# A change to a kernel

A Trainium2 kernel in Tile. Each change is traced through the code before it is run; then its result is given, and at the end why.

## The inputs

From the reference program:

~~~python
D_MODEL = 1024
BATCH = 1
SEQ = 128
DEPTH = 2
DEC_BATCH = 1
DEC_SEQ = 512
PAST_LEN = 128
GRID_W = 64
HEAD_DIM = 64
H_A = 8
KVH_A = 2
H_B = 4
H_C = 4
WINDOW = 128
BLOCK = 128
NA_ROWS = 8
NA_COLS = 16
ROPE_BASE = 10000.0
N_EXPERTS = 16
CAPACITY_FACTOR = 2
D_FF = 1024
LN_EPS = 1e-6
kernel_name = "hybrid_diffusion_parallel_heads_step"
F32 = jnp.float32
_drawn_inputs = setup_inputs
def setup_inputs(seed: int = 0) -> dict:
    key = jax.random.key(seed)
    ks = jax.random.split(key, 26)
    beta = (8 * DEPTH) ** -0.25
    d_in = sum(_split_sizes())
    nrm = lambda k, shape, s=1.0: jax.random.normal(k, shape, F32) * s
    dec0 = jnp.asarray(np.log(-np.log(1.0 - 2.0 ** (-5.0 - np.arange(H_C)))), F32)
    return {
        "x_prompt": nrm(ks[0], (BATCH, SEQ, D_MODEL)),
        "x_sample": nrm(ks[1], (DEC_BATCH, DEC_SEQ, D_MODEL)),
        "cache_attn_a_k": nrm(ks[2], (DEC_BATCH, DEPTH, PAST_LEN, KVH_A, HEAD_DIM)),
        "cache_attn_a_v": nrm(ks[3], (DEC_BATCH, DEPTH, PAST_LEN, KVH_A, HEAD_DIM)),
        "cache_attn_b_k": nrm(ks[4], (DEC_BATCH, DEPTH, PAST_LEN, H_B, HEAD_DIM)),
        "cache_attn_b_v": nrm(ks[5], (DEC_BATCH, DEPTH, PAST_LEN, H_B, HEAD_DIM)),
        "state_ret": nrm(ks[6], (DEC_BATCH, DEPTH, 2, H_C, HEAD_DIM, HEAD_DIM)),
        "c": nrm(ks[7], (DEC_BATCH, D_MODEL)),
        "c_ctx": nrm(ks[8], (D_MODEL,)),
        "w_ada": nrm(ks[9], (DEPTH, D_MODEL, 6 * D_MODEL), 0.5 * D_MODEL ** -0.5),
        "b_ada": nrm(ks[10], (DEPTH, 6 * D_MODEL), 0.01),
        "w_in": nrm(ks[11], (DEPTH, D_MODEL, d_in), D_MODEL ** -0.5),
        "w_out": nrm(ks[12], (DEPTH, D_MODEL, D_MODEL), beta * D_MODEL ** -0.5),
        "attn_sink": nrm(ks[13], (DEPTH, H_A), 0.5),
        "na_rpb": nrm(ks[14], (DEPTH, H_B, 2 * NA_ROWS - 1, 2 * NA_COLS - 1), 0.5),
        "ret_decay": jnp.broadcast_to(dec0, (DEPTH, 2, H_C)) + nrm(ks[15], (DEPTH, 2, H_C), 0.05),
        "ret_gn": 1.0 + nrm(ks[16], (DEPTH, H_C * HEAD_DIM), 0.02),
        "ln1_g": 1.0 + nrm(ks[17], (DEPTH, D_MODEL), 0.02),
        "ln1_b": nrm(ks[18], (DEPTH, D_MODEL), 0.01),
        "ln2_g": 1.0 + nrm(ks[19], (DEPTH, D_MODEL), 0.02),
        "ln2_b": nrm(ks[20], (DEPTH, D_MODEL), 0.01),
        "w_router": nrm(ks[21], (DEPTH, D_MODEL, N_EXPERTS), D_MODEL ** -0.5),
        "w_gate_up": nrm(ks[22], (DEPTH, N_EXPERTS, D_MODEL, 2 * D_FF), D_MODEL ** -0.5),
        "w_down": nrm(ks[23], (DEPTH, N_EXPERTS, D_FF, D_MODEL), beta * D_FF ** -0.5),
    }
def setup_inputs(seed=0):
    import zlib
    import numpy as np
    out = dict(_drawn_inputs(seed))
    spreads = {}
    factors = {'cache_attn_a_k': 8.0,
     'cache_attn_a_v': 8.0,
     'cache_attn_b_k': 64.0,
     'cache_attn_b_v': 64.0,
     'state_ret': 5.184,
     'attn_sink': 32.542,
     'na_rpb': 64.0,
     'ret_gn': 52.068,
     'ln1_b': 2.695}
    for name, (base, spread) in spreads.items():
        noise = np.random.default_rng([zlib.crc32(name.encode()), seed]).standard_normal(out[name].shape)
        drawn = base * np.exp(spread * noise) if base else spread * noise
        out[name] = __import__('jax').numpy.asarray(drawn.astype(out[name].dtype))
    for name, factor in factors.items():
        out[name] = (out[name] * factor).astype(out[name].dtype)
    return out
~~~

## The kernel

This version passes the check below. Parts that the changes do not touch are left out, as marked.

~~~python
import math
from contextlib import ExitStack
import numpy as np
import concourse.bass as bass
import concourse.tile as tile
from concourse import mybir
from concourse.bass import IndirectOffsetOnAxis
from concourse._compat import with_exitstack
F32 = mybir.dt.float32
F32R = mybir.dt.float32r
I32 = mybir.dt.int32
U32 = mybir.dt.uint32
AF = mybir.ActivationFunctionType
ALU = mybir.AluOpType
AX = mybir.AxisListType
DEPTH = 2
DM = 1024
NLAT = 512
NCTX = 128
NTOK = NLAT + NCTX
NT = NTOK // 128
HD = 64
NE = 16
CAPL = 64
CAPC = 16
CAP = CAPL + CAPC
ALPHA = (2 * DEPTH) ** 0.25
EPS = 1e-6
NEG = -1e30
GRID_W = 64
ROWS = 8
C_ID, C_SEL, C_N, C_REV, C_OFF, C_END = 0, 128, 136, 138, 266, 267
T_COS, T_SIN, T_M1, T_M2 = 0, 512, 1024, 1536
E_SUM = 9
KL = 9
KF = 4
NX = 2
GC = 1
ZL = 5
PO = 4
PT_ = 4
ZA = 1
AV = 2
EM = 1
EA = 4
LF = 2
SL = 2
SP_ = 4
MA = "00110011"
KS = 0
KE = [4, 4, 4, 5, 5, 5, 6, 6, 6]
RA = 2
RB = 1
RC = 1
RD = 2
WB = 1
OR1 = ["C0", "C1", "L0", "H0", "C2", "L1", "H1", "S0", "C3", "L2", "H2", "T0", "S1", "C4", "L3", "H3", "T1", "S2", "L4", "H4", "T2", "T3", "S3", "T4", "S4"]
OR2 = ["C0", "C1", "L0", "C2", "L1", "C3", "L2", "C4", "L3", "L4"]
RS = 0
XG = 0
PG = 0
YK = 2
RX = 2
PA = "ap"
PQ = "ap"
ST = 1
YO = 3
YS = 1
PR = "ro"
PGS = "gs"
NR = 1
WG = 1
WO = "0101"
PZ = "orz"
PY = "oz"
PI = 2
NQ = 2
YT = [8, 8, 8, 8, 3]
W1 = 1
ZS = 0
BG = [1, 1, 1, 1, 1, 1, 1, 1, 1, 2, 1, 2, 1, 2, 1, 1, 1, 1, 1, 1, 1, 1, 1, 1, 1, 1, 1, 1, 1, 1, 1, 1, 1, 1, 1, 1, 1, 1, 1, 1, 1, 1, 1, 1, 1, 1, 1, 1]
RZ = 0
WF = 1
NG = 0
SPN = 1
RE = 1
WN = 4
NI = 1
IP = 1
IN = "12355"
IW = 1
SQ = "S"
IE = "GG"
AA = 1
QG = 0
XF = 2
WK = 0
MF = "VAVAVVVV"
MC = "VVVVGGGG"
CN = 1
WS = 0
GA = 2
CP = 0
NB = 0
P2 = "ABACA"
CA = 0
TD = 1
PB = "ABABA"
SG = "0"
HG = "10000"
N_SLOTS = 25
KO = 1
MP = 2
TA = 5
TX = (1, 0)
AH_P = 1
KP = 2
KQ = 5
TX_ = 2
TK = 256
WP = 2
GP = 4
class Slots:
    def __init__(self, pool, n):
        self.pool, self.free_, self.n = pool, list(range(n)), 0
        self.of = {}
    def get(self, dt=F32, what="t"):
        i = self.free_.pop(0)
        self.n += 1
        t = self.pool.tile([128, 2048], dt, tag=f"s{i}", name=f"{what}_{self.n}")
        self.of[id(t)] = (i, t)
        return t
    def again(self, t, dt, what):
        self.free_.insert(0, self.of.pop(id(t))[0])
        return self.get(dt, what)
    def free(self, *ts):
        for t in ts:
            self.free_.append(self.of.pop(id(t))[0])
class Halves:
    def __init__(self, sl):
        self.sl, self.spare, self.of, self.hold = sl, {}, {}, False
    def get(self, dt=F32, what="h"):
        if self.spare.get(dt):
            t, i = self.spare[dt].pop(0)
        else:
            t, i = self.sl.get(dt, what), 0
            self.spare.setdefault(dt, []).append((t, 1))
        v = t[:, 1024 * i:1024 * i + 1024]
        self.of[id(v)] = (v, t, i, dt)
        return v
    def free(self, *vs):
        for v in vs:
            _, t, i, dt = self.of.pop(id(v))
            other = [x for x in self.spare.get(dt, []) if x[0] is t]
            if other and not self.hold:
                self.spare[dt].remove(other[0])
                self.sl.free(t)
            else:
                self.spare.setdefault(dt, []).append((t, i))
    def release(self):
        self.hold = False
        for dt, v in self.spare.items():
            for t, _ in [x for x in v if x[1] == 0]:
                if (t, 1) in [(y[0], y[1]) for y in v if y[0] is t]:
                    v[:] = [x for x in v if x[0] is not t]
                    self.sl.free(t)
class Ahead:
    def __init__(self, sl, ld):
        self.sl, self.ld, self.todo, self.have, self.spare, self.n, self.first = sl, ld, [], [], None, 0, None
    def add(self, aps):
        self.todo += aps
    def load(self):
        t = self.sl.get(F32, "w")
        if self.n > 0:
            self.n -= 1
            self.first(t, self.todo.pop(0))
        else:
            self.ld(t, self.todo.pop(0))
        self.have.append(t)
    def fill(self, n, keep):
        while self.todo and len(self.have) < n and len(self.sl.free_) > keep:
            self.load()
    def next(self):
        if not self.have:
            self.load()
        return self.have.pop(0)
def drain(g):
    while True:
        try:
            next(g)
        except StopIteration as r:
            return r.value
def run_all(order, **gens):
    while gens:
        for g in order:
            if g in gens:
                try:
                    next(gens[g])
                except StopIteration:
                    del gens[g]
                else:
                    yield
@with_exitstack
def hybrid_backbone_kernel(ctx: ExitStack, tc: tile.TileContext, a: dict):
    nc = tc.nc
    PS = bass.MemoryType.PSUM
    fx = ctx.enter_context(tc.tile_pool(name="fx", bufs=1))
    sm = ctx.enter_context(tc.tile_pool(name="sm", bufs=2))
    slp = ctx.enter_context(tc.tile_pool(name="slp", bufs=1))
    ps = ctx.enter_context(tc.tile_pool(name="ps", bufs=2, space=PS))
    dr = ctx.enter_context(tc.tile_pool(name="dr", bufs=1, space=bass.MemoryType.DRAM))
    sl = Slots(slp, N_SLOTS)
    hf = Halves(sl)
    def psA():
        return ps.tile([128, 512], F32, tag="A", name="pA", bufs=4)
    def psB():
        return ps.tile([128, 512], F32, tag="B", name="pB", bufs=2)
    def psC():
        return ps.tile([128, 512], F32, tag="C", name="pC", bufs=2)
    pieces, wslots, m0, m1 = {}, [], [], []
    def open_work():
        wslots[:] = [sl.get(F32, "work") for _ in range(2)]
        v = [x[:, 512 * i:512 * i + 512] for x in wslots for i in range(4)]
        pieces.update({"w": v[0:4], "wr": v[4:6], "wt": v[6:8]})
    def less_work():
        sl.free(wslots.pop())
        v = pieces["w"]
        pieces.update({"w": v[0:2], "wt": v[2:4]})
    def close_work():
        sl.free(*wslots)
        pieces.clear()
    def work(tag="w"):
        p = pieces[tag].pop(0)
        pieces[tag].append(p)
        return p
    V, S, G, T = nc.vector, nc.scalar, nc.gpsimd, nc.tensor
    queue = [nc.sync]
    def ld(out, in_):
        return queue[0].dma_start(out, in_)
    st = nc.sync.dma_start
    def f32(x):
        return x.bitcast(F32)
    ahead = Ahead(sl, ld)
    def ahead_layer(l):
        ahead.add([a["win"][l, ci] for ci in (2, 0, 1, 3, 4, 5, 8, 7, 6, 9)])
        ahead.add([a["wout"][l, k // 2, k % 2] for k in range(4)])
        for e in range(NE + 1):
            if e < NE:
                ahead.add([a["wgu"][l, e, 128 * ko:128 * ko + 128] for ko in range(8)])
            if e > 0:
                ahead.add([a["wdn"][l, e - 1, k] for k in range(4)])
# ... lines 252 to 279 left out
    lo_op, hi_op = [], []
    def split(hi, lo, src, parts=1, E=V):
        w = src.shape[-1] // parts
        for i in range(parts):
            s = (Ellipsis, slice(w * i, w * i + w)) if parts > 1 else (Ellipsis,)
            hi_op[:] = [S.activation(hi[s], src[s], AF.Copy)]
            lo_op[:] = [E.tensor_tensor(lo[s], src[s], f32(hi[s]), op=ALU.subtract)]
    def mm3(out, lh, ll, rh, rl, first, last):
        T.matmul(out, lh, rh, start=first, stop=False)
        T.matmul(out, lh, rl, start=False, stop=False)
        T.matmul(out, ll, rh, start=False, stop=last)
    def mm3x2(pairs):
        for x, y, first, last in ((0, 0, True, False), (0, 1, False, False), (1, 0, False, True)):
            for out, lh, ll, rh, rl in pairs:
                T.matmul(out, (lh, ll)[x], (rh, rl)[y], start=first, stop=last)
    def copy(i, out, in_):
        if i % 2:
            V.tensor_copy(out, in_)
        else:
            S.activation(out, in_, AF.Copy)
    cst = fx.tile([128, C_END], F32, name="cst")
    ld(cst, a["cst"])
    ident = cst[:, C_ID:C_ID + 128]
    par = fx.tile([128, 40], F32, name="par")
    ld(par, a["par"])
    sink = par[:, 0:16].rearrange("p (l h) -> p l h", l=2)
    cT = fx.tile([128, 16], F32, name="cT")
    ld(cT, a["cT"])
    cE = fx.tile([128, 41], F32, name="cE")
    V.memset(cE, math.e)
    aff2 = [fx.tile([128, 32], F32, name=f"aff{i}") for i in range(2)]
    for i in range(2):
        V.memset(aff2[i], 0.0)
    selc = fx.tile([32, 2, 32], F32, name="selc")
    V.memset(selc, 0.0)
    half = fx.tile([128, 8], F32, name="half")
    V.memset(half, -0.5)
    def expo(out, x, n):
        return G.tensor_tensor(out, cE[:x.shape[0], :n], x, op=ALU.pow)
    pool_last, dve_last = [], []
    def rsqrt(out, var, n, name):
        v = sm.tile([128, n], F32, name=name, tag=name)
        dve_last[:] = [V.tensor_scalar(v, var, EPS, None, op0=ALU.add).ins]
        pool_last[:] = [G.tensor_tensor(out, v, half[:, :n], op=ALU.pow).ins]
# ... lines 324 to 328 left out
    V.tensor_scalar(mexp, mexp, 1.0, None, op0=ALU.add)
    V.reciprocal(mexp, mexp)
    mst = fx.tile([128, 8, 32], F32, name="mst")
    V.memset(mst, 0.0)
    V.tensor_mul(mst[:, :, 0:2], cT.rearrange("p (k c) -> p k c", c=2), mexp.rearrange("p (k c) -> p k c", c=2))
    mrow = [dr.tile([2, 12, 512], F32, name=f"mrow{l}") for l in range(DEPTH)]
    znd = [dr.tile([NTOK, DM], F32, name=f"znd{l}") for l in range(DEPTH)]
    acc = [dr.tile([NTOK, DM], F32, name=f"acc{l}") for l in range(DEPTH)]
    xres = dr.tile([NTOK, DM], F32, name="xres")
    decR = dr.tile([2, 20, 128], F32, name="decR")
    decT = dr.tile([2, 4, 256], F32, name="decT")
    dcy = {}
    def decays():
        lg = fx.tile([128, 24], F32, name="lg")
# ... lines 343 to 348 left out
        E = fx.tile([128, 2, 20], F32, name="E")
# ... lines 350 to 352 left out
        gp = fx.tile([128, 16], F32, name="gp")
# ... lines 354 to 359 left out
        ET = work()[0:40, 0:128]
# ... lines 361 to 368 left out
    def decay_tables(l):
        DT = m0[0][:, 0:512].rearrange("p (h i) -> p h i", h=4)
        rev = work()
        src = bass.AP(tensor=decT.tensor, offset=decT.offset + l * 1024,
                      ap=[[1, 128], [256, 4], [1, 128]])
# ... lines 374 to 388 left out
    def turn_rows(mb, r):
        pt = psC()
        for cc in range(4):
            T.matmul(pt[:, 8 * cc:8 * cc + 8], mb[r, 128 * cc:128 * cc + 128], cst[r, C_SEL:C_SEL + 8],
                     start=True, stop=True)
        return pt[:, 0:32].rearrange("p (cc g c) -> p cc g c", cc=4, g=4)
    def ada_first(l):
        m = modT[l] = fx.tile([128, 4, 4, 2], F32, name="modT", tag="modT")
# ... lines 397 to 423 left out
    def ada(l, qs):
        for q in qs:
# ... lines 426 to 445 left out
            if q == 1:
                mod2[l] = fx.tile([128, 2, 2, 4, 2], F32, name="mod2", tag="mod2")
# ... lines 448 to 452 left out
    def sh1(l, ko, c):
        return modT[l][:, ko % 4, ko // 4, c:c + 1]
    def sc1(l, ko, c):
        return modT[l][:, ko % 4, 2 + ko // 4, c:c + 1]
    def mrow_b(l, c, j, out):
        n, m = out.shape
        ld(out, bass.AP(tensor=mrow[l].tensor, offset=mrow[l].offset + (c * 12 + j) * 512,
                        ap=[[0, n], [1, m]]))
    def in_row_b(ap, out):
        n = out.shape[0]
        ld(out, bass.AP(tensor=ap.tensor, offset=ap.offset, ap=[[0, n], [1, ap.shape[-1]]]))
    class HT:
        pass
    def alloc_hT():
        h = HT()
        h.hi = [sl.get(F32R, "hhi") for _ in range(2)]
        h.lo = [sl.get(F32R, "hlo") for _ in range(2)]
        h.cx = sl.get(F32R, "hcx")
        return h
    def modulate(e, x, scale, shift):
        if e == "A":
            S.activation(x, x, AF.Identity, scale=scale, bias=shift)
        else:
            (G if e == "G" else V).tensor_scalar(x, x, scale, shift, op0=ALU.mult, op1=ALU.add)
# ... lines 477 to 480 left out
        for kk in range(2):
# ... lines 482 to 506 left out
    def ln_stats(z):
        bs = sm.tile([128, 2, 6], F32, name="bs", tag="bs")
# ... lines 509 to 514 left out
        mv = sm.tile([128, 2], F32, name="mv", tag="mv")
        V.bn_aggr(mv, bs.rearrange("p a b -> p (a b)"))
        rs = sm.tile([128, 1], F32, name="rs1", tag="rs1")
        rsqrt(rs, mv[:, 1:2], 1, "rsv1")
        nm = sm.tile([128, 1], F32, name="nmr", tag="nmr")
        (G if NG else V).tensor_scalar(nm, mv[:, 0:1], rs, -1.0, op0=ALU.mult, op1=ALU.mult)
        return rs, nm
    def hT_tile(h, t, xn, GB):
        c = 1 if t == 4 else 0
        for kk in range(2):
            E = G if HG[t] in ("3", str(kk + 1)) else V
# ... lines 526 to 546 left out
    def hl(h, ko):
        kk, j = divmod(ko, 4)
        return h.hi[kk][:, 512 * j:512 * j + 512], h.lo[kk][:, 512 * j:512 * j + 512]
    def hc(h, ko):
        return h.cx[:, 128 * ko:128 * ko + 128], h.cx[:, 1024 + 128 * ko:1024 + 128 * ko + 128]
    def wchunk(l, ci):
        return weights(AH_P, KP, WP)
    def lat_cols_(h, w, s):
        p = psA()
        for ko in range(8):
            o = 256 * ko + 128 * s
            hi, lo = hl(h, ko)
            mm3(p, w[0][:, o:o + 128], w[1][:, o:o + 128], hi, lo, ko == 0, ko == 7)
            if ko % YK == YK - 1:
                yield
        return p
    def lat_toks(h, w, t):
        p = psA()
        for ko in range(8):
            o = 256 * ko
            hi, lo = hl(h, ko)
            mm3(p[:, 0:256], hi[:, 128 * t:128 * t + 128], lo[:, 128 * t:128 * t + 128],
                w[0][:, o:o + 256], w[1][:, o:o + 256], ko == 0, ko == 7)
            if ko % (2 * YK) == 2 * YK - 1:
                yield
        return p
    def ctx_toks_(h, w, p=None):
        p = p or psA()
        for ko in range(8):
            o = 256 * ko
            hi, lo = hc(h, ko)
            mm3(p[:, 0:256], hi, lo, w[0][:, o:o + 256], w[1][:, o:o + 256], ko == 0, ko == 7)
            if ko % (2 * YK) == 2 * YK - 1:
                yield
        return p
    def ctx_T(tok, n):
        p = psC()
        for j in range(n):
            T.transpose(p[:, 128 * j:128 * j + 128], tok[:, 128 * j:128 * j + 128], ident)
        return p[:, 0:128 * n]
    A_POS = [[0, 1, 3], [0, 1, 2, 3], [1, 2, 3, 4], [2, 3, 4]]
    shuf = [(i + 16) % 32 for i in range(32)]
    def rope(t0, tab):
        t1 = work()
        V.stream_shuffle(out=t1, in_=t0, mask=shuf)
        G.tensor_tensor(t0, t0, tab[:, T_COS:T_COS + 512], op=ALU.mult)
        V.tensor_mul(t1, t1, tab[:, T_SIN:T_SIN + 512])
        V.tensor_add(t0, t0, t1)
    def first_w(l):
        return weights(AH_P, KP, SP_, E=G if l and SG == '1' else V)
# ... lines 597 to 632 left out
    def mixer(l, h, A, bg):
        n_steps = [0]
        def step():
            for _ in range(BG[n_steps[0]] if l == 0 else 1):
                next(bg, None)
            n_steps[0] += 1
        def lat_cols(w, s):
            return lat_cols_(h, w, s)
        def ctx_toks(w):
            return ctx_toks_(h, w)
        cs4 = sl.get(F32R, "cs")
        catA = sl.get(F32, "catA")
        def rows(j):
            return slice(64 * (j % 2), 64 * (j % 2) + 64)
        def soft_prep(mx, n, sk):
            if sk is not None:
                V.tensor_max(mx, mx, sk)
            nm = sm.tile([128, n], F32, name="nm", tag="nm", bufs=4)
            V.tensor_scalar(nm, mx, -1.0, None, op0=ALU.mult)
            es = None
            if sk is not None:
                es = sm.tile([128, n], F32, name="es", tag="es", bufs=4)
                V.tensor_add(es, sk, nm)
                S.activation(es, es, AF.Exp)
            return nm, es
        def soft_den(den, es):
            if es is not None:
                V.tensor_add(den, den, es)
            V.reciprocal(den, den)
        def ctx_attn(qh, ql, kh, kl, nh, sk, s):
# ... lines 663 to 665 left out
            mx = sm.tile([128, nh], F32, name="mx", tag="mx", bufs=4)
            V.tensor_reduce(mx, p[:, 0:128 * nh].rearrange("p (j k) -> p j k", j=nh), axis=AX.X, op=ALU.max)
            nm, es = soft_prep(mx, nh, sk)
            den = sm.tile([128, nh], F32, name="den", tag="den", bufs=4)
# ... lines 670 to 679 left out
        def turn_probs(s, W, PT):
            for i in range(2):
                o = (s.shape[-1] // 2) * i
                pt = psC()
                for b in range(W // 128):
                    T.transpose(pt[:, 128 * b:128 * b + 128], s[:, o + 128 * b:o + 128 * b + 128], ident)
                copy(i, PT[:, W * i:W * i + W], pt[:, 0:W])
        def normed(po, nh, den):
            V.reciprocal(den, den)
            tok = work("wt")
            V.tensor_tensor(tok[:, 0:64 * nh].rearrange("p (j d) -> p j d", j=nh),
                            po[:, 0:64 * nh].rearrange("p (j d) -> p j d", j=nh),
                            den[:, :, None].to_broadcast([128, nh, 64]), op=ALU.mult)
            return ctx_T(tok, nh // 2)
# ... lines 694 to 715 left out
        def ctxA():
# ... lines 717 to 719 left out
            for kv in range(2):
# ... lines 721 to 725 left out
                PT = wa[:, 1024 + 512 * kv:1536 + 512 * kv]
# ... lines 727 to 735 left out
        def attnA():
# ... lines 737 to 741 left out
            def scores(qb, j):
                pos = A_POS[qb]
                W = 128 * len(pos)
                mask = (tab[:, M1 + 128:M1 + 512], tab[:, M1:M1 + 512], tab[:, M2:M2 + 512], tab[:, M2:M2 + 384])[qb]
                if j == 0:
                    qbs[qb] = (psA(), sm.tile([128, 8], F32, name="denA", tag="denA"))
                den = qbs[qb][1]
                s = hf.get(F32, "sA")
                mx = sm.tile([128, 2], F32, name="mx", tag="mx2", bufs=4)
# ... lines 751 to 772 left out
            def values(qb, j, s):
                pos = A_POS[qb]
                n = len(pos)
                W = 128 * n
                po, den = qbs[qb]
                PT = hf.get(F32, "PTA")
# ... lines 779 to 795 left out
        def staged(units, scores, values):
            prev = None
            for u in units:
                s = scores(*u)
                yield
                if prev is not None:
                    yield from values(*prev)
                prev = (*u, s)
            yield from values(*prev)
        B = {}
# ... lines 806 to 868 left out
        def attnB():
            qB, kB, vB = B["qB"], B["kB"], B["vB"]
            vv = vB[:, 0:1280].rearrange("p (b d) -> p b d", b=5)
            KB = [(0, 1), (1, 2), (2, 3), (0, 3)]
            ns = {}
            def scores(n, aa):
                if aa == 0:
                    ns[n] = (psA(), sm.tile([128, 4], F32, name="denB", tag="denB"))
# ... lines 877 to 880 left out
                mx = sm.tile([128, 2], F32, name="mx", tag="mx2", bufs=4)
# ... lines 882 to 903 left out
            def values(n, aa, s):
                kb = (KB[n][0], KB[n][1], 4)
                po, den = ns[n]
                PT = hf.get(F32, "PTB")
# ... lines 908 to 946 left out
        C = {}
        def projC():
# ... lines 949 to 962 left out
            for aa in range(2):
                p = yield from lat_cols(w, aa)
                S.activation(qk[:, 1024 + 512 * aa:1536 + 512 * aa], p, AF.Copy, scale=0.125)
                step()
                yield
            p = yield from ctx_toks(w)
            sl.free(*w)
            S.activation(vcx[:, 1792:2048], p[:, 0:256], AF.Copy, scale=0.125)
            V.tensor_copy(vcx[:, 1536:1792], ctx_T(vcx[:, 1792:2048], 2))
            w = wchunk(l, 6)
            for aa in range(2):
                p = yield from lat_cols(w, aa)
                S.activation(qk[:, 512 * aa:512 * aa + 512], p, AF.Copy)
                step()
                yield
            p = yield from ctx_toks(w)
            sl.free(*w)
            tok = work()
            S.activation(tok[:, 0:256], p[:, 0:256], AF.Copy)
            V.tensor_copy(vcx[:, 1280:1536], ctx_T(tok, 2))
        def projG():
# ... lines 984 to 1000 left out
        def states():
# ... lines 1002 to 1015 left out
            for t in (0, 3, 1, 2, 4):
                if t < 4:
                    pt = psC()
                    for aa in range(2):
                        T.transpose(pt[:, 128 * aa:128 * aa + 128],
                                    kC[:, 512 * aa + 128 * t:512 * aa + 128 * t + 128], ident)
                    kt = work()
                    S.activation(kt[:, 0:256], pt[:, 0:256], AF.Copy)
                else:
                    kt = cxC[:, 512:768]
# ... lines 1026 to 1028 left out
                for d in range(2):
                    z = E[:, l, 8:12] if d == 0 else E[:, l, 4:8]
                    V.tensor_tensor(vzv[:, :, d, :], v4, z[:, :, None].to_broadcast([128, 4, 64]), op=ALU.mult)
                pk = psA()
                for aa in range(2):
# ... lines 1034 to 1054 left out
        def retention(t, cs):
            qC, vcx, gC, Sv, DT, xi = (C[k] for k in ("qk", "vcx", "g", "Sv", "DT", "xi"))
            kC, vC, cxC = qC[:, 1024:2048], vcx[:, 0:1280], vcx[:, 1280:2048]
            def qk(j, x):
                r, aa = rows(j), j // 2
                if t < 4:
                    return (qC if x == 0 else kC)[r, 512 * aa + 128 * t:512 * aa + 128 * t + 128]
                return cxC[r, 256 * x + 128 * aa:256 * x + 128 * aa + 128]
            AT = work("wr")
# ... lines 1064 to 1073 left out
            if t < 4:
                o = 1024 + 512 * (t % 2)
                qx = m0[0][:, o:o + 512]
                V.tensor_tensor(qx.rearrange("p (a d i) -> p a d i", a=2, d=2),
                                qC[:, 0:1024].rearrange("p (a i) -> p a i", a=2)[:, :, None, 128 * t:128 * t + 128]
                                .to_broadcast([128, 2, 2, 128]), xi, op=ALU.mult)
            yield
            po = psA()
            for aa in range(2):
# ... lines 1083 to 1087 left out
                for hh in range(2):
                    o = 128 * aa + 64 * hh
                    T.matmul(po[:, o:o + 64], ATv[:, aa, hh, :], vC[:, 256 * t + o:256 * t + o + 64],
                             start=(t == 4), stop=(t == 4 or hh == 1))
            p4 = po[:, 0:256].rearrange("p (h e) -> p h e", h=4)
            mu = sm.tile([128, 4], F32, name="mu", tag="mu")
# ... lines 1094 to 1097 left out
            s4 = dd[:, 256:512].rearrange("p (h e) -> p h e", h=4)
            V.tensor_tensor(d4, p4, mu[:, :, None].to_broadcast([128, 4, 64]), op=ALU.subtract)
            S.activation(dd[:, 256:512], dd[:, 0:256], AF.Square)
            var = sm.tile([128, 4], F32, name="var", tag="var")
            V.tensor_reduce(var, s4, axis=AX.X, op=ALU.add)
            V.tensor_scalar(var, var, 1.0 / HD, None, op0=ALU.mult)
            rs = sm.tile([128, 4], F32, name="rs", tag="rs")
            rsqrt(rs, var, 4, "rsv")
            V.tensor_tensor(d4, d4, rs[:, :, None].to_broadcast([128, 4, 64]), op=ALU.mult)
            V.tensor_mul(dd[:, 0:256], dd[:, 0:256], gC[:, 256 * t:256 * t + 256])
            yield
            split(cs[:, 768:1024], cs[:, 1792:2048], ctx_T(dd, 2))
        def prep():
            W = G if WG else V
# ... lines 1112 to 1114 left out
            lnT = fx.tile([128, 2, 8], F32, name="lnT", tag="lnT")
            ld(lnT, a["ln1T"][l].rearrange("p (x k) -> p x k", x=2))
            GB1 = fx.tile([128, 2, 2, 8], F32, name="GB1", tag="GB1")
            m2 = mod2[l].rearrange("p x g cc c -> p x c (g cc)")
            W.tensor_tensor(GB1, m2[:, 1:2].to_broadcast([128, 2, 2, 8]),
                            lnT[:, :, None, :].to_broadcast([128, 2, 2, 8]), op=ALU.mult)
            W.tensor_tensor(GB1[:, 1], GB1[:, 1], m2[:, 0], op=ALU.add)
            wrG = m1[0][:, 0:512].rearrange("p (x c k e) -> p x c k e", x=2, c=2, k=8)
            for x in range(2):
                for c in range(2):
                    W.tensor_tensor(wrG[:, x, c], wr, GB1[:, x, c][:, :, None].to_broadcast([128, 8, 16]),
                                    op=ALU.mult)
            ones = m1[0][:, 1792:1920]
# ... lines 1128 to 1132 left out
            V.tensor_reduce(wsum.rearrange("p x c e -> p (x c) e"),
                            pw.rearrange("p (y k e) -> p y e k", y=4, k=8), axis=AX.X, op=ALU.add)
            R.update(GB1=GB1, wrG=wrG, wsum=wsum)
            yield
        R = {}
        def projection():
            yield from projC()
            yield from run_all(PGS, g=projG(), s=states())
            for _ in bg:
                yield
            yield from prep()
            for t in range(NR):
                css[t] = sl.get(F32R, "cs")
                yield from retention(t, css[t])
# ... lines 1147 to 1151 left out
        def gates(n):
            g = hf.get(F32, "g1")
            for c in range(2):
                mrow_b(l, c, 4 + n, g[:, 512 * c:512 * c + 512])
            return g
        g1 = [gates(0)]
        m1_, GB1, wrG, wsum = m1[0], R["GB1"], R["wrG"], R["wsum"]
        lgs = m1[0][:, 1920:2000]
        affT = m1_[0:32, 512:896]
# ... lines 1161 to 1163 left out
        TT = m1[0][0:64, 1536:1600].rearrange("p (x n) -> p x n", x=2)
        RR = m1[0][0:64, 1600:1664].rearrange("p (x n) -> p x n", x=2)
        def topk(w, other, k, vals, ids, off):
            n = w.shape[0]
            ix = fx.tile([32, CAPL], U32, name="ix", tag="ix")[0:n]
            for r in range(k // 8):
                s = slice(8 * r, 8 * r + 8)
                V.max(vals[:, s], w)
                if r < k // 8 - 1:
                    V.match_replace(other, vals[:, s], w, -1.0)
                V.max_index(ix[:, s], vals[:, s], w)
                w, other = other, w
            V.tensor_scalar(ids, ix[:, 0:k], off, None, op0=ALU.add)
        zs, bss, started = [], [], set()
        def out_mm(t, w, p, kos):
            cs = css[t]
            for ko in kos:
                wh, wl = w[ko // 4]
                o = 512 * (ko % 4)
                mm3(p, cs[:, 128 * ko:128 * ko + 128], cs[:, 1024 + 128 * ko:1152 + 128 * ko],
                    wh[:, o:o + 512], wl[:, o:o + 512], ko == 0, ko == 7)
# ... lines 1185 to 1201 left out
        pe_last, act_last = [], []
        def z_T(t, kk):
            p = psC()
            z = zs[t]
            for j in range(4):
                mm = T.transpose(p[:, 128 * j:128 * j + 128], z[:, 512 * kk + 128 * j:512 * kk + 128 * j + 128], ident)
            if PI > 1:
                pe_last[:] = [mm.ins]
            hT = work()
            S.activation(hT, p, AF.Copy)
            yield
            pl = psB()
            for j in range(4):
                mm = T.matmul(pl[:, 0:16], hT[:, 128 * j:128 * j + 128], wrG[:, 0, t // 4, 4 * kk + j, :],
                              start=(j == 0), stop=(j == 3))
            pe_last[:] = [mm.ins]
            return pl[:, 0:16]
        def first_logits(t):
            p = yield from z_T(t, 0)
            V.tensor_copy(lgs[:, 16 * t:16 * t + 16], p)
        stats = {}
        def row_stats(t):
            mv = sm.tile([128, 2], F32, name="mv", tag="mvo", bufs=4)
            V.bn_aggr(mv, bss[t].rearrange("p a b -> p (a b)"))
            rs = sm.tile([128, 1], F32, name="rs1", tag="rs1o", bufs=4)
            rsqrt(rs, mv[:, 1:2], 1, "rsv1o")
            nmu = sm.tile([128, 2], F32, name="nmu", tag="nmu", bufs=4)
            V.tensor_scalar(nmu[:, 0:1], mv[:, 0:1], -1.0, None, op0=ALU.mult)
            V.tensor_mul(nmu[:, 1:2], nmu[:, 0:1], rs)
            stats[t] = rs, nmu
        def router(t):
# ... lines 1233 to 1240 left out
            mx = sm.tile([128, 1], F32, name="rmx", tag="rmx", bufs=4)
            V.tensor_reduce(mx, lg, axis=AX.X, op=ALU.max)
            ex = sm.tile([128, 16], F32, name="ex", tag="ex", bufs=4)
            if RE:
                V.tensor_scalar(mx, mx, -1.0, None, op0=ALU.mult)
                den = sm.tile([128, 1], F32, name="rden", tag="rden", bufs=4)
                S.activation(ex, lg, AF.Exp, bias=mx, accum_out=den)
                V.reciprocal(mx, den)
            else:
                lt = sm.tile([128, 16], F32, name="lt", tag="lt", bufs=4)
# ... lines 1251 to 1264 left out
        def init(stage, after):
            for t in [t for t in to_init if int(IN[t]) <= stage]:
                to_init.remove(t)
                z = zs[t]
                with tc.issue_after(after):
                    G.tensor_tensor(z, z, agb[0][:, 0:1024], op=ALU.mult)
                G.tensor_tensor(z, z, agb[0][:, 1024:2048], op=ALU.add)
                st(acc[l][128 * t:128 * t + 128], z)
                hf.free(z)
                if t == NT - 1:
                    sl.free(*agb)
        to_init = []
        agb = []
        def start_rows():
            agb.append(sl.get(F32, "lngb"))
            in_row_b(a["ln1g"][l:l + 1], agb[0][:, 0:1024])
            in_row_b(a["ln1b"][l:l + 1], agb[0][:, 1024:2048])
            S.activation(agb[0], agb[0], AF.Copy, scale=ALPHA)
        wo = [weights(AH_P, KP, E=G if WO[i] == "1" else V) for i in range(2)]
        for t in range(NT):
            ret = iter(())
            for u in range(t + 2):
                if u == NT or u < NR or u in started:
                    continue
                started.add(u)
# ... lines 1290 to 1308 left out
            if t < 4:
                split(cs[:, 0:512], cs[:, 1024:1536], catA[:, 512 * t:512 * t + 512])
                src = catB.rearrange("p (j n) -> p j n", j=2)[:, :, 128 * t:128 * t + 128]
                split(cs[:, 512:768].rearrange("p (j n) -> p j n", j=2),
                      cs[:, 1536:1792].rearrange("p (j n) -> p j n", j=2), src)
            if t == 3:
                sl.free(catA)
# ... lines 1316 to 1327 left out
        for t in range(NT):
# ... lines 1329 to 1334 left out
            ahead.fill(99, KO)
        topk(affT[:, 0:256], affT2, CAPL, cand[:, 0], cand[:, 1], cst[0:32, C_OFF:C_OFF + 1])
        drain(router(NT - 1))
        init(5, pool_last[0])
        topk(affT[0:16, 256:384], affT2[0:16, 0:128], CAPC, selc[0:16, 0, 0:CAPC], selc[0:16, 1, 0:CAPC], float(NLAT))
        V.tensor_copy(canR, cand[:, :, ::-1])
        gsel = fx.tile([96, 2, 32], F32, name="gsel", tag="gsel")
# ... lines 1342 to 1348 left out
        V.tensor_tensor(ge, v0, v1, op=ALU.is_ge)
# ... lines 1350 to 1354 left out
        idx = fx.tile([CAP, 16], I32, name="idx", tag="idx")
# ... lines 1356 to 1360 left out
        for w in wo:
            sl.free(*w)
        return gsel, idx, (last.ins, act_last[0]), GB1, init
    def moe(l, gsel, idx, crit, GB1, init):
        gateL = fx.tile([128, 16], F32, name="gateL", tag="gateL")
        gateC = fx.tile([64, 32], F32, name="gateC", tag="gateC")
        for n in range(2):
            V.tensor_copy(gateL[64 * n:64 * n + 64], gsel[0:64, 0, 0:16])
            V.tensor_copy(gateC[32 * n:32 * n + 32], gsel[64:96, 0, :])
        g2 = hf.get(F32, "g2")
        for n in range(2):
            mrow_b(l, 0, 10 + n, g2[64 * n:64 * n + 64, 0:512])
            mrow_b(l, 1, 10 + n, g2[32 * n:32 * n + 32, 512:1024])
        def gather(e):
            xg = hf.get(F32, "xg")
            r = G.indirect_dma_start(out=xg[0:CAP, 0:1024], out_offset=None, in_=znd[l],
                                     in_offset=IndirectOffsetOnAxis(ap=idx[:, e:e + 1], axis=0))
            g_last[:] = [r.ins]
            return xg
        g_last = []
        def ld_after(out, in_):
            with tc.issue_after(g_last[0]):
                G.dma_start(out, in_)
        xTs = sl.get(F32, "xT")
        aTs = hf.get(F32, "aT")
        bufs = [xTs[:, 0:768], xTs[:, 1024:1792]]
        for x in bufs + [aTs]:
            G.memset(x[:, 512:768], 0.0)
        def turned_x(src, first=False):
            dst = bufs.pop(0)
            bufs.append(dst)
            dl = dst[:, 0:512].rearrange("p (k n) -> p k n", k=8)
            dc = dst[:, 512:768].rearrange("p (k n) -> p k n", k=8)
            for kk in range(2):
                p = psC()
                for j in range(4):
                    ko = 4 * kk + j
                    T.transpose(p[:, CAP * j:CAP * j + CAP], src[0:CAP, 128 * ko:128 * ko + 128], ident[0:CAP, 0:CAP])
                pv = p[:, 0:4 * CAP].rearrange("p (j n) -> p j n", j=4)
                for c, d, n0, n in ((0, dl, 0, CAPL), (1, dc, CAPL, CAPC)):
                    dk = d[:, 4 * kk:4 * kk + 4, 0:n]
                    if not first or kk == 0:
                        for i, op in ((0, ALU.mult), (1, ALU.add)):
                            V.tensor_tensor(dk, dk if i else pv[:, :, n0:n0 + n],
                                            GB1[:, i, c, 4 * kk:4 * kk + 4][:, :, None].to_broadcast([128, 4, n]), op=op)
                    else:
                        for j in range(4):
                            S.activation(dk[:, j], pv[:, j, n0:n0 + n], AF.Identity,
                                         scale=GB1[:, 0, c, 4 * kk + j:4 * kk + j + 1],
                                         bias=GB1[:, 1, c, 4 * kk + j:4 * kk + j + 1])
            hf.free(src)
            return dst
        def turned_act(act):
            p = psC()
            for j in range(4):
                T.transpose(p[:, 128 * j:128 * j + 128], act[:, 128 * j:128 * j + 128], ident)
            S.activation(aTs[:, 0:512].rearrange("p (n j t) -> p j n t", n=2, j=4),
                         p.rearrange("p (j n t) -> p j n t", j=4, n=2), AF.Copy)
            p = psC()
            for j in range(4):
                T.transpose(p[:, 128 * j:128 * j + 128], act[:, 512 + 128 * j:640 + 128 * j], ident)
            pv = p.rearrange("p (j g n t) -> p j g n t", j=4, g=2, n=2)
            gT = aTs[:, 768:896].rearrange("p (j n t) -> p j n t", j=4, n=2)
            cv = aTs[:, 512:768].rearrange("p (n j t) -> p j n t", n=2, j=4)
            for n in range(2):
                S.activation(gT[:, :, n], pv[:, :, 0, n, 0:CAPC], AF.Silu)
                V.tensor_tensor(cv[:, :, n, 0:CAPC], gT[:, :, n], pv[:, :, 1, n, 0:CAPC], op=ALU.mult)
            hf.free(act)
            return aTs
        def lat(p, x, w, ko):
            for n in range(2):
                for i in range(2):
                    g = 2 * n + i
                    T.matmul(p[32 * g:32 * g + 32], x[:, 64 * ko + 32 * i:64 * ko + 32 * i + 32],
                             w[:, 512 * n:512 * n + 512], start=(ko == 0), stop=(ko == 7))
        def cxt(p, g, x, w, ko, first, last):
            T.matmul(p[32 * g:32 * g + 32], x[:, 512 + 32 * ko:544 + 32 * ko], w, start=first, stop=last)
        def gate_up(e, xT, prev, xg):
            nxt = None
            pl, pc = [psA(), psA()], psA()
            for ko in range(8):
                if ko == TX_ and xg is not None:
                    nxt = turned_x(xg)
                if ko == TA and prev is not None:
                    prev = turned_act(prev)
                ahead.fill(99, keep(e))
                w = ahead.next()
                for q in range(2):
                    lat(pl[q], xT, w[:, 1024 * q:1024 * q + 1024], ko)
                for n in range(4):
                    cxt(pc, n, xT, w[:, 512 * n:512 * n + 512], ko, ko == 0, ko == 7)
                sl.free(w)
            act = hf.get(F32, "act")
            S.activation(act[:, 0:512], pl[0], AF.Silu)
            V.tensor_mul(act[:, 0:512], act[:, 0:512], pl[1])
            S.activation(act[:, 512:1024], pc, AF.Copy)
            return act, prev, nxt
        def down(e, aT):
            last = e == NE - 1
            y = hf.get(F32, "y")
            yy = (hf.get(F32R, "yh"), hf.get(F32R, "yl")) if last else None
            pl, pc = psB(), psB()
            for k in range(4):
                ahead.fill(99, keep(e))
                w = ahead.next()
                for i in range(2):
                    lat(pl, aT, w[:, 1024 * i:1024 * i + 1024], 2 * k + i)
                for i in range(2):
                    for n in range(2):
                        cxt(pc, 2 * i + n, aT, w[:, 1024 * i + 512 * n:1024 * i + 512 * n + 512], 2 * k + i, k == 0, k == 3)
                sl.free(w)
            for n in range(2):
                r = slice(64 * n, 64 * n + 64)
                V.scalar_tensor_tensor(y[0:CAPL, 512 * n:512 * n + 512], pl[r], gateL[r, e:e + 1], g2[r, 0:512],
                                       op0=ALU.mult, op1=ALU.mult)
            tC = hf.get(F32, "yC")
            S.activation(tC[0:64, 0:512], pc[64:128], AF.Copy)
            V.tensor_tensor(tC[0:64, 512:1024], pc[0:64], tC[0:64, 0:512], op=ALU.add)
            for n in range(2):
                r = slice(32 * n, 32 * n + CAPC)
                V.scalar_tensor_tensor(y[CAPL:CAP, 512 * n:512 * n + 512], tC[r, 512:1024], gateC[r, e:e + 1],
                                       g2[r, 512:1024], op0=ALU.mult, op1=ALU.mult)
            hf.free(tC)
            if last:
                split(yy[0][0:CAP], yy[1][0:CAP], y[0:CAP])
                sl.free(xTs)
                hf.free(y, aTs)
                return yy
            G.indirect_dma_start(out=acc[l], out_offset=IndirectOffsetOnAxis(ap=idx[:, e:e + 1], axis=0),
                                 in_=y[0:CAP, 0:1024], in_offset=None, compute_op=ALU.add)
            hf.free(y)
        def keep(e):
            return KL if e >= 14 else KQ
        accs, hot = [], []
        def one_hot():
            io = hf.get(F32, "iota")
            ld(io[0:CAP, 0:NTOK],
               bass.AP(tensor=a["iota"].tensor, offset=a["iota"].offset, ap=[[0, CAP], [1, NTOK]]))
            hot.append(hf.get(F32R, "onehot"))
            V.tensor_scalar(hot[0][0:CAP, 0:NTOK], io[0:CAP, 0:NTOK], gsel[0:CAP, 1, NE - 1:NE], None,
                            op0=ALU.is_equal)
            hf.free(io)
        hf.hold = True
        xgs = [gather(e) for e in range(GA)]
        init(6, g_last[0])
        ahead.n, ahead.first = NQ, ld_after
        xT, prev = turned_x(xgs[0], True), None
        for e in range(NE):
            if e == E_SUM:
                one_hot()
            if e + GA < NE:
                xgs.append(gather(e + GA))
            act, aT, xT = gate_up(e, xT, prev, xgs[e + 1] if e + 1 < NE else None)
            init(7, g_last[0])
            if prev is not None:
                down(e - 1, aT)
            prev = act
        hf.release()
        if AA == 1:
            accs.extend([hf.get(F32, "acc") for _ in range(NT)])
        open_work()
        if AA == 2:
            accs.extend([hf.get(F32, "acc") for _ in range(NT)])
        ahead.fill(KF, 4)
        yh, yl = down(NE - 1, turned_act(prev))
        for t in range(NT):
            if AA == 0:
# ... lines 1528 to 1537 left out
        def combine(t):
            ps_ = []
            for n in range(2):
                s = slice(512 * n, 512 * n + 512)
                p = {"A": psA, "B": psB, "C": psC}[(PB if l + 1 < DEPTH else P2)[t]]()
                if c_last and t >= CP and (n == 0 or CN):
                    with tc.issue_after(c_last[-2 if CP == 2 and len(c_last) > 1 else -1]):
                        T.matmul(p, ident, accs[t][:, s], start=True, stop=False)
                else:
                    T.matmul(p, ident, accs[t][:, s], start=True, stop=False)
                T.matmul(p, oh[0:CAP, 128 * t:128 * t + 128], yh[0:CAP, s], start=False, stop=False)
                mm = T.matmul(p, oh[0:CAP, 128 * t:128 * t + 128], yl[0:CAP, s], start=False, stop=True)
                if CN or n:
                    c_last.append(mm.ins)
                ps_.append(p)
# ... lines 1553 to 1555 left out
        return combine, sums.ins
    first = {}
    def ln2(l, combine, sums):
        h = GB = A = None
        if l + 1 < DEPTH:
            w = first_w(l + 1) if WB == 1 else first.get(l + 1)
            queue[0] = G if SQ == "G" or QG else nc.sync
            with tc.issue_after(sums):
                A, tile_A = start_A(l + 1, w)
            queue[0] = nc.sync
            h = alloc_hT()
        gb = None
        if h is None or not RZ:
            gb = sl.get(F32, "ln2")
            queue[0] = G if SQ == "G" or QG else nc.sync
            with tc.issue_after(sums):
                in_row_b(a["ln2g"][l:l + 1], gb[:, 0:1024])
                in_row_b(a["ln2b"][l:l + 1], gb[:, 1024:2048])
            queue[0] = nc.sync
        if h is not None:
            lnT = fx.tile([128, 2, 8], F32, name="lnT", tag="lnT")
            ld(lnT, a["lnT"][l].rearrange("p (x k) -> p x k", x=2))
            GB = fx.tile([128, 2, 8, 2], F32, name="GBT", tag="GBT")
# ... lines 1579 to 1584 left out
        def norm(t):
            z, x = xs[t]
            rs, nm = ln_stats(z)
            for n in range(2):
                s = slice(512 * n, 512 * n + 512)
                S.activation(x[:, s], z[n], AF.Identity, scale=rs, bias=nm)
                if h is None:
                    (G if t < EM else V).tensor_tensor(x[:, s], x[:, s], gb[:, 512 * n:512 * n + 512], op=ALU.mult)
                    (G if t < EA else V).tensor_tensor(x[:, s], x[:, s], gb[:, 1024 + 512 * n:1536 + 512 * n], op=ALU.add)
                    st((a["o_ys"][128 * t:128 * t + 128] if t < 4 else a["o_yp"])[:, s], x[:, s])
            if h is None:
                hf.free(x)
        def turn_tile(t):
            hT_tile(h, t, xs[t][1], GB)
# ... lines 1599 to 1613 left out
        for f, t in [(o[0], int(o[1])) for o in (OR2 if h is None else OR1)]:
# ... lines 1615 to 1622 left out
            else:
                tile_A(h, t)
        if gb is not None:
            sl.free(gb)
        return h, A
# ... lines 1628 to 1632 left out
    def bg0():
        yield from ada(0, [1, 2])
        yield from ada(1, [0])
    def bg1():
        yield from ada(1, [1, 2])
# ... lines 1638 to 1640 left out
def _const_block():
    c = np.zeros((128, C_END), np.float32)
    c[:, C_ID:C_ID + 128] = np.eye(128)
    for g in range(4):
        for k in range(2):
            c[32 * g + k, C_SEL + 2 * g + k] = 1.0
    c[:, C_REV:C_REV + 128] = np.eye(128)[::-1]
    c[16:32, C_OFF] = 256
    c[:, C_N] = np.arange(128)
    c[:, C_N + 1] = 127 - np.arange(128)
    return c
# ... lines 1652 to 1684 left out
def _layout(i):
    f = {k: np.asarray(v) for k, v in i.items()}
    L = DEPTH
# ... lines 1688 to 1707 left out
    m["win"] = w.reshape(L, 8, 128, 10, 256).transpose(0, 3, 2, 1, 4).reshape(L, 10, 128, 2048)
    rows = cols[:512] + list(range(512, 1024))
    w = f["w_out"][:, rows, :]
    m["wout"] = w.reshape(L, 2, 4, 128, 2, 512).transpose(0, 4, 1, 3, 2, 5).reshape(L, 2, 2, 128, 2048)
    m["wgu"] = f["w_gate_up"]
# ... lines 1713 to 1742 left out
_OUTS = {
# ... lines 1744 to 1748 left out
def kernel(**inputs):
# ... lines 1750 to 1754 left out
    for k, v in arrays.items():
        a[k] = nc.dram_tensor(k, v.shape, mybir.dt.from_np(v.dtype), kind="ExternalInput").ap()
    for k, s in _OUTS.items():
        a[k] = nc.dram_tensor(k, s, F32, kind="ExternalOutput").ap()
# ... lines 1759 to 1771 left out
~~~

## The check

Each version is built for the chip and then run in the instruction-level simulator with its race detector on. The run must end, and the outputs must be finite and agree with the reference within bounds. A version can fail by a data race, a semaphore race, a deadlock, NaN or inf, wrong values, a read of memory that it has not written, or a refusal by the build. The simulator fills memory that was never written with NaN and refuses most reads of bytes that still belong to an earlier tile. Tile gives a tile its slot at its first write; tiles of one tag take their slots in the order in which the code first writes them, while other ready work may be reordered; a deadlock over slots is found when the kernel is built. The race detector takes semaphore waits and drains, with what follows from them, as order. Queue order serves between TensorE's matmuls and transposes, except in the row-tile case below; on another engine it does not order a compute instruction's write after an earlier compute instruction's read, whatever the distance. It also counts as data races, when nothing orders them, two engines on one PSUM bank and 32-partition quadrant, reads included; two matmuls from different row tiles of one tiling mode into one bank and quadrant; and two Pool instructions in which different Q7 cores both read or both write the same 16 partitions, the cores being counted from each operand's start partition. A wait on an engine's compute instruction covers its earlier compute instructions. Most reads of SBUF or PSUM bytes last written under another tensor's name are refused, padding included.

## Change 1, to the kernel above

~~~diff
--- before.py
+++ after.py
@@ -1372,7 +1372,7 @@
             mrow_b(l, 0, 10 + n, g2[64 * n:64 * n + 64, 0:512])
             mrow_b(l, 1, 10 + n, g2[32 * n:32 * n + 32, 512:1024])
         def gather(e):
-            xg = hf.get(F32, "xg")
+            xg = xgb[e % 3]
             r = G.indirect_dma_start(out=xg[0:CAP, 0:1024], out_offset=None, in_=znd[l],
                                      in_offset=IndirectOffsetOnAxis(ap=idx[:, e:e + 1], axis=0))
             g_last[:] = [r.ins]
@@ -1384,13 +1384,28 @@
         xTs = sl.get(F32, "xT")
         aTs = hf.get(F32, "aT")
         bufs = [xTs[:, 0:768], xTs[:, 1024:1792]]
-        for x in bufs + [aTs]:
+        for x in bufs:
             G.memset(x[:, 512:768], 0.0)
+        def squares(out, rows, q):
+            V.transpose(out, rows.rearrange("p (k q f) -> p k q f", q=4, f=32)[:, :, q, :])
         def turned_x(src, first=False):
             dst = bufs.pop(0)
             bufs.append(dst)
             dl = dst[:, 0:512].rearrange("p (k n) -> p k n", k=8)
             dc = dst[:, 512:768].rearrange("p (k n) -> p k n", k=8)
+            if not first:
+                turn = hf.get(F32, "turn")
+                tl = turn[:, 0:512].rearrange("p (k n) -> p k n", k=8)
+                t_c = turn[:, 512:768].rearrange("p (k n) -> p k n", k=8)
+                for g, out in ((0, tl[:, :, 0:32]), (1, tl[:, :, 32:64]), (2, t_c)):
+                    for q in range(4):
+                        squares(out[32 * q:32 * q + 32], src[32 * g:32 * g + 32, 0:1024], q)
+                for c, d, tr, n in ((0, dl, tl, CAPL), (1, dc, t_c, CAPC)):
+                    for i, op in ((0, ALU.mult), (1, ALU.add)):
+                        V.tensor_tensor(d[:, :, 0:n], d[:, :, 0:n] if i else tr[:, :, 0:n],
+                                        GB1[:, i, c, :][:, :, None].to_broadcast([128, 8, n]), op=op)
+                hf.free(turn)
+                return dst
             for kk in range(2):
                 p = psC()
                 for j in range(4):
@@ -1399,7 +1414,7 @@
                 pv = p[:, 0:4 * CAP].rearrange("p (j n) -> p j n", j=4)
                 for c, d, n0, n in ((0, dl, 0, CAPL), (1, dc, CAPL, CAPC)):
                     dk = d[:, 4 * kk:4 * kk + 4, 0:n]
-                    if not first or kk == 0:
+                    if kk == 0:
                         for i, op in ((0, ALU.mult), (1, ALU.add)):
                             V.tensor_tensor(dk, dk if i else pv[:, :, n0:n0 + n],
                                             GB1[:, i, c, 4 * kk:4 * kk + 4][:, :, None].to_broadcast([128, 4, n]), op=op)
@@ -1408,23 +1423,18 @@
                             S.activation(dk[:, j], pv[:, j, n0:n0 + n], AF.Identity,
                                          scale=GB1[:, 0, c, 4 * kk + j:4 * kk + j + 1],
                                          bias=GB1[:, 1, c, 4 * kk + j:4 * kk + j + 1])
-            hf.free(src)
+            V.memset(xgb[0][64:96], 0.0)
             return dst
         def turned_act(act):
-            p = psC()
-            for j in range(4):
-                T.transpose(p[:, 128 * j:128 * j + 128], act[:, 128 * j:128 * j + 128], ident)
-            S.activation(aTs[:, 0:512].rearrange("p (n j t) -> p j n t", n=2, j=4),
-                         p.rearrange("p (j n t) -> p j n t", j=4, n=2), AF.Copy)
-            p = psC()
-            for j in range(4):
-                T.transpose(p[:, 128 * j:128 * j + 128], act[:, 512 + 128 * j:640 + 128 * j], ident)
-            pv = p.rearrange("p (j g n t) -> p j g n t", j=4, g=2, n=2)
-            gT = aTs[:, 768:896].rearrange("p (j n t) -> p j n t", j=4, n=2)
-            cv = aTs[:, 512:768].rearrange("p (n j t) -> p j n t", n=2, j=4)
+            for g in range(4):
+                n, i = divmod(g, 2)
+                dv = aTs[:, 256 * n:256 * n + 256].rearrange("p (j t) -> p j t", j=4)[:, :, 32 * i:32 * i + 32]
+                for q in range(4):
+                    squares(dv[32 * q:32 * q + 32], act[32 * g:32 * g + 32, 0:512], q)
             for n in range(2):
-                S.activation(gT[:, :, n], pv[:, :, 0, n, 0:CAPC], AF.Silu)
-                V.tensor_tensor(cv[:, :, n, 0:CAPC], gT[:, :, n], pv[:, :, 1, n, 0:CAPC], op=ALU.mult)
+                dv = aTs[:, 512 + 128 * n:640 + 128 * n].rearrange("p (j t) -> p j t", j=4)
+                for q in range(4):
+                    squares(dv[32 * q:32 * q + 32], act[32 * n:32 * n + 32, 512:1024], q)
             hf.free(act)
             return aTs
         def lat(p, x, w, ko):
@@ -1453,7 +1463,11 @@
             act = hf.get(F32, "act")
             S.activation(act[:, 0:512], pl[0], AF.Silu)
             V.tensor_mul(act[:, 0:512], act[:, 0:512], pl[1])
-            S.activation(act[:, 512:1024], pc, AF.Copy)
+            S.activation(act[0:64, 512:1024], pc[0:64], AF.Silu)
+            up = hf.get(F32, "up")
+            S.activation(up[0:64, 0:512], pc[64:128], AF.Copy)
+            V.tensor_mul(act[0:64, 512:1024], act[0:64, 512:1024], up[0:64, 0:512])
+            hf.free(up)
             return act, prev, nxt
         def down(e, aT):
             last = e == NE - 1
@@ -1501,7 +1515,11 @@
                             op0=ALU.is_equal)
             hf.free(io)
         hf.hold = True
-        xgs = [gather(e) for e in range(GA)]
+        xgb = [hf.get(F32, "xg") for _ in range(3)]
+        xgs = [gather(0)]
+        for x in xgb[1:]:
+            V.memset(x[64:96], 0.0)
+        xgs += [gather(e) for e in range(1, GA)]
         init(6, g_last[0])
         ahead.n, ahead.first = NQ, ld_after
         xT, prev = turned_x(xgs[0], True), None
@@ -1515,6 +1533,7 @@
             if prev is not None:
                 down(e - 1, aT)
             prev = act
+        hf.free(*xgb)
         hf.release()
         if AA == 1:
             accs.extend([hf.get(F32, "acc") for _ in range(NT)])
~~~

### Trace

1. Hunks in order.
- `gather`: takes `xgb[e % 3]` instead of a fresh half. It writes rows 0:80.
- Memset loop: `aTs[:, 512:768]` is no longer zeroed.
- New `squares`: a VectorE 32×32 transpose, input viewed as `[32, k, 32]`.
- `turned_x`, not first: new half `turn`, 12 transposes, 4 `tensor_tensor`, no PSUM.
- `turned_x`, first: the condition becomes `kk == 0`, and `hf.free(src)` becomes `V.memset(xgb[0][64:96], 0.0)`.
- `turned_act`: the PE transposes, `psC` tiles and `gT` go. 24 `squares` write `aTs[:, 0:768]`.
- `gate_up`: the context Silu and product move here, through a new half `up`.
- Set-up: three halves `xgb`, with memsets of rows 64:96 of `xgb[1]` and `xgb[2]`.
- After the loop: `hf.free(*xgb)`.

2. Ring rotation, GA = 2. Trip e issues `gather(e+2)`, then `gate_up` calls `turned_x(xgs[e+1])` at ko = 2.
- e=0: the gather writes `xgb[2]` and the turn reads `xgb[1]`.
- e=1: `gather(3)` writes `xgb[0]` and the turn reads `xgb[2]`.
- e=7: `gather(9)` writes `xgb[0]` and the turn reads `xgs[8]` = `xgb[2]`.
- e=13: `gather(15)` writes `xgb[0]` and the turn reads `xgs[14]` = `xgb[2]`.
- e=14: the turn reads `xgs[15]` = `xgb[0]`. At e=15 `xg` is None.
Is a buffer overwritten before it is read? `gather(e+2)` reuses the buffer of expert e−1, which was read in trip e−2, earlier in trace order. Tile draws the write-after-read edge from the tile's access history, so each expert is turned from its own rows.

3. Rows 80:96. Group g=2 reads `src[64:96, 0:1024]`, but the gather writes only `xg[0:CAP]` = 0:80. Who writes 80:96 under this name?
- `xgb[1]` and `xgb[2]`: the memsets precede `gather(1)` and `gather(2)`, which then rewrite 64:80.
- `xgb[0]`: the first turn reads only `src[0:CAP]`. The memset follows those PE transposes as a write after read, and precedes `gather(3)` as a write after write with a DMA. Both are tracked.
The first quadrant-wide read of `xgb[0]` is in trip e=2, after the memset and `gather(3)`. Nothing later writes 80:96, so the zeros stay. In layer 1 the buffers are fetched and zeroed again.

4. Layout of `turned_x`. The Trainium skill, VectorE: DVE Perf Modes, says the DVE transposes independent 32×32 blocks from SBUF to SBUF. With 1024 columns, `(k q f)` gives k = 8, and input element [t, k, f] is feature 128k+32q+f of token 32g+t. The output `[32q+f, k, t]` then holds feature 128k+(32q+f) at partition 32q+f. `tl` column k·64+32g+t matches the `x[:, 64*ko+32*i : +32]` that `lat` reads. `t_c` column 512+32k+t matches `cxt`. `GB1[:, i, c, :]` is [128, 8], broadcast to [128, 8, n], and its index k is ko, as in the old `4*kk+j`. All 128 partitions of `turn[:, 0:768]` are written over q = 0..3 before the multiply. `dc[:, :, 16:32]` keeps the zeros of the retained memset of `bufs`, since only `0:n` is written.

5. Is the transpose operand legal? Input and output both span 32 partitions and start at 0, 32, 64 or 96, with the same [32, 8, 32] or [32, 4, 32] shape and fp32. The start quadrants differ when g ≠ q. The hang warning on the same page concerns an instruction with two SBUF inputs in different quadrants, and `squares` has one input. The GPSIMD page of the Trainium skill notes that the DVE shuffle's free any-quadrant routing needs at most 32 active partitions, and that count is met here. For a transpose across quadrants with a three-dimensional pattern the Trainium skill does not say. The printed operands break no stated rule, so this stays a residual risk at build.

6. `gate_up` context path. `cxt(pc, n, ...)` writes partitions 32n:32n+32 with weight columns 512n:512n+512. As `pl[0]` (columns 0:1024) is the gate, n = 0,1 are gate and n = 2,3 are up. The old view `(j g n t)` has g=0 on partitions 0:64, which agrees. `pc[0:64]` through Silu goes to `act[0:64, 512:1024]`, and `pc[64:128]` is copied to `up[0:64]`. Row 32n+t of the gate meets row 32n+t of up. Both PSUM reads are on ScalarE, after the closing matmuls, so no second engine touches the bank of `pc`. The VectorE multiply has both SBUF inputs starting at partition 0. Rows t = 16..31 come from zero columns of `xT`, so they give Silu(0)·0 = 0, which is finite.

7. `turned_act`, latent part. `act` partitions are 64n+32i+t, so g = 2n+i, and column 128j+32q+f is ff feature 512n+128j+32q+f. The destination column is 256n+64j+32i+t. `down` reads `x[:, 64*ko+32*i]` with ko = 4n+j, which is 256n+64j+32i. For g=3, j=3 this is columns 480:512, the last block.

8. Context part and the dropped memset. The destination is 512+128n+32j+t, equal to 512+32·ko. All 32 values of t are now written, for j = 0..3, n = 0,1 and q = 0..3, so `aTs[:, 512:768]` is fully written before the first `down`. Reads of `act[:, 512:1024]` stop at partition 64, so the unwritten rows 64:128 are never touched. The padding columns carry the zeros of step 6. `aTs` is now first written in trip e=1 unless its partner half was written earlier. Could that late write cause a slot cycle? If `aTs` opens a fresh tile, the next `hf.get` takes its partner. The previous tile of that tag was freed before the get, and none of its readers depends on `aTs`.

9. Waits that go with removed code. Among the turns, `psC` use falls to the first one only. `aTs` is rewritten by VectorE in trip e+1 after the matmuls of `down(e-1)` read it, which is a tracked edge, as is `act` from ScalarE to VectorE. `hf.free(src)` is gone from both paths and `hf.free(*xgb)` frees each view once. The `id` keys match because `xgb` holds the view objects that `hf.get` returned.

10. Slot count under `hf.hold`. Before, the peak in a trip was two or three `xg` halves live, plus `prev`, `act`, `y` and `tC`. Now three `xgb` are always held. At ko=2: three `xgb`, `prev` and `turn`. At the end of `gate_up`: three `xgb`, `act` and `up`. In `down`: three `xgb`, `act`, `y` and `tC`, which is six against five before (two `xg`, `act`, `y`, `tC`). That is at most one more half, so one slot. `ahead.fill(99, keep(e))` leaves at least 5 slots free, and 9 from e=14. After `hf.release()` all freed pairs return before `accs` (5 halves) and `open_work` (2 slots). The exact free count depends on lines left out, but `keep` covers this growth. `turn` and `up` are written before being read, within the regions read.

11. Forecast. The ring order, both layouts, the padding and the slot budget close on printed lines. The riskiest new access is the read of `src[64:96]` beyond the gathered rows, closed by `V.memset(x[64:96], 0.0)` and `V.memset(xgb[0][64:96], 0.0)`. The only open point is the builder's acceptance of the cross-quadrant strided transpose, which is possible rather than shown. The version is expected to pass.

Verdict before the run: it passes the check (chance of passing: 72 in 100).

### Result

The version passed the check.

## Why change 1 passed

A near version read memory that it had not written, or went out of bounds:

~~~text
RuntimeError: Attempt to read data for sbuf tensor xg_142_3733 (id: 311) accessed memory that's potentially conflicting with
  - lngb_135_3361 (line 130, id: 267)
~~~

From that version to this one:

~~~diff
--- before.py
+++ after.py
@@ -1373,5 +1373,5 @@
             mrow_b(l, 1, 10 + n, g2[32 * n:32 * n + 32, 512:1024])
         def gather(e):
-            xg = hf.get(F32, "xg")
+            xg = xgb[e % 3]
             r = G.indirect_dma_start(out=xg[0:CAP, 0:1024], out_offset=None, in_=znd[l],
                                      in_offset=IndirectOffsetOnAxis(ap=idx[:, e:e + 1], axis=0))
@@ -1401,5 +1401,4 @@
                     for q in range(4):
                         squares(out[32 * q:32 * q + 32], src[32 * g:32 * g + 32, 0:1024], q)
-                hf.free(src)
                 for c, d, tr, n in ((0, dl, tl, CAPL), (1, dc, t_c, CAPC)):
                     for i, op in ((0, ALU.mult), (1, ALU.add)):
@@ -1425,5 +1424,5 @@
                                          scale=GB1[:, 0, c, 4 * kk + j:4 * kk + j + 1],
                                          bias=GB1[:, 1, c, 4 * kk + j:4 * kk + j + 1])
-            hf.free(src)
+            V.memset(xgb[0][64:96], 0.0)
             return dst
         def turned_act(act):
@@ -1517,5 +1516,9 @@
             hf.free(io)
         hf.hold = True
-        xgs = [gather(e) for e in range(GA)]
+        xgb = [hf.get(F32, "xg") for _ in range(3)]
+        xgs = [gather(0)]
+        for x in xgb[1:]:
+            V.memset(x[64:96], 0.0)
+        xgs += [gather(e) for e in range(1, GA)]
         init(6, g_last[0])
         ahead.n, ahead.first = NQ, ld_after
@@ -1531,4 +1534,5 @@
                 down(e - 1, aT)
             prev = act
+        hf.free(*xgb)
         hf.release()
         if AA == 1:
~~~

The riskiest place is the third group in `turned_x`. For `g` = 2, `squares` reads `src[32 * g:32 * g + 32, 0:1024]`, rows 64:96, while the gather writes only `xg[0:CAP, 0:1024]`, rows 0:80. The original kernel was safe because its PE transposes read only `src[0:CAP, ...]`.

The near version kept `xg = hf.get(F32, "xg")` with no memset. The message names a read of `xg_142_3733` conflicting with `lngb_135_3361`, the tile that `start_rows` takes from the same slot pool. It gives no rows; likely these are the 16 rows 80:96, still holding the earlier tile's bytes. The deciding rule is the check's refusal of such reads, seen in the message.

The passing version fixes three buffers, `xg = xgb[e % 3]`. `V.memset(x[64:96], 0.0)` covers `xgb[1]` and `xgb[2]` before `gather(1)` and `gather(2)`. `V.memset(xgb[0][64:96], 0.0)` follows the first turn and precedes `gather(3)`, whose buffer is first read over 64:96 in trip e = 2. Nothing later writes rows 80:96.

By the code, those rows land in `t_c[:, :, 16:32]`, and the multiply reads only `tr[:, :, 0:n]` with n = 16, so the stale values would likely not reach an output. On the chip: not run.

The trace in hindsight. Step 3 decided it: it found the read past `CAP` and named both memsets.

Step 10 miscounts the halves of the kernel before the change. "Two or three `xg` halves live" is false: two gathers precede the loop, the first turn frees one, and each later gather is followed by a turn that frees one, so there were never three. Also false is "six against five before (two `xg`, `act`, `y`, `tC`)". Trip e gathers `xgs[e+2]` and the old turn frees `xgs[e+1]` before `down`, so one `xg` was live there: four halves. The growth in `down` is two halves up to trip 13, and three in trips 14 and 15, which gather nothing; it is not "at most one more half".

Step 10 also rested on left-out lines for the free count, and step 5 left the builder's acceptance open. The pass settles both for the build and the simulator: the slots sufficed and the cross-quadrant strided `V.transpose` was accepted. It settles nothing about the chip.

To carry over. When a transpose that read only the filled rows of a gathered tile is replaced by 32×32 block transposes, check whether the last block reaches past the filled rows, and who writes those rows under that tile's name before the first such read, for every buffer of the ring.
